# A change to a kernel

A Trainium2 kernel in Tile. Each change is traced through the code before it is run; then its result is given, and at the end why.

## The inputs

From the reference program:

~~~python
D_MODEL = 1024
BATCH = 1
SEQ = 1024
DEPTH = 1
GLA_HEADS = 4
GLA_DK = D_MODEL // (2 * GLA_HEADS)
GLA_DV = D_MODEL // GLA_HEADS
GLA_RANK = 16
GLA_TAU = 16.0
GLA_CHUNK = 64
MLSTM_HEADS = 4
MLSTM_INNER = D_MODEL
MLSTM_DH = MLSTM_INNER // MLSTM_HEADS
MLSTM_CONV = 4
MLSTM_BLOCK = 4
MLSTM_NBLK = MLSTM_INNER // MLSTM_BLOCK
MLSTM_CHUNK = 64
FOX_HEADS = 8
FOX_DH = D_MODEL // FOX_HEADS
FOX_QBLOCK = 128
N_BRANCH = 3
D_FF = ((8 * D_MODEL // 3 + 255) // 256) * 256
FFN_CONV = 3
EPS = 1e-6
IN_SPLITS = (
    GLA_HEADS * GLA_DK, GLA_HEADS * GLA_DK, GLA_HEADS * GLA_DV, GLA_RANK, GLA_HEADS * GLA_DV,
    MLSTM_INNER, MLSTM_INNER,
    FOX_HEADS * FOX_DH, FOX_HEADS * FOX_DH, FOX_HEADS * FOX_DH, FOX_HEADS, FOX_HEADS * FOX_DH,
    N_BRANCH * D_MODEL,
)
N_IN = sum(IN_SPLITS)
kernel_name = 'hybrid_gla_mlstm_fox_convffn'
_first_inputs = setup_inputs
_narrow_inputs = setup_inputs
~~~

The reference program's inputs, by name, type and shape:

~~~text
x: float32 [1, 1024, 1024]
norm_mix: float32 [1, 1024]
w_in: float32 [1, 1024, 12312]
b_gate: float32 [1, 3, 1024]
gla_w_lr: float32 [1, 16, 512]
gla_b_lr: float32 [1, 512]
gla_norm: float32 [1, 1024]
mlstm_conv_w: float32 [1, 4, 1024]
mlstm_conv_b: float32 [1, 1024]
mlstm_wq: float32 [1, 256, 4, 4]
mlstm_wk: float32 [1, 256, 4, 4]
mlstm_wv: float32 [1, 256, 4, 4]
mlstm_w_i: float32 [1, 3072, 4]
mlstm_b_i: float32 [1, 4]
mlstm_w_f: float32 [1, 3072, 4]
mlstm_b_f: float32 [1, 4]
mlstm_skip: float32 [1, 1024]
mlstm_norm: float32 [1, 1024]
fox_b_f: float32 [1, 8]
w_branch: float32 [1, 3, 1024, 1024]
w_out: float32 [1, 1024, 1024]
norm_ffn: float32 [1, 1024]
ffn_w_up: float32 [1, 1024, 5632]
ffn_conv_w: float32 [1, 3, 5632]
ffn_conv_b: float32 [1, 5632]
ffn_w_down: float32 [1, 2816, 1024]
norm_final: float32 [1024]
~~~

## The kernel

This version passes the check below. Parts that the changes do not touch are left out, as marked.

~~~python
from contextlib import ExitStack
import concourse.bass as bass
import concourse.tile as tile
from concourse import mybir
F32 = mybir.dt.float32
F32R = mybir.dt.float32r
BF16 = mybir.dt.bfloat16
I32 = mybir.dt.int32
AF = mybir.ActivationFunctionType
ALU = mybir.AluOpType
PSUM = bass.MemoryType.PSUM
P = 128
T = 1024
D = 1024
KT = 8
NFF = 22
# ... lines 17 to 20 left out
for _name, _count in (
    ("nm", 8), ("nf", 8), ("bg", 24), ("blr", 4), ("gn", 8), ("cw", 32), ("cb", 8),
    ("sk", 8), ("mn", 8), ("fw", 132), ("fb", 44), ("gb", 1), ("fxb", 1),
):
    COLS[_name] = _n
# ... lines 26 to 35 stand in the diff
        self.written = set()
        self.const = ctx.enter_context(tc.tile_pool(name="const", bufs=1))
        self.dram = ctx.enter_context(tc.tile_pool(name="dram", bufs=1, space=bass.MemoryType.DRAM))
        self.psa = ctx.enter_context(tc.tile_pool(name="psa", bufs=4, space=PSUM))
        self.psg = ctx.enter_context(tc.tile_pool(name="psg", bufs=4, space=PSUM))
        self.big = ctx.enter_context(tc.tile_pool(name="big", bufs=1, reuse_waits="tile"))
        self.swp = ctx.enter_context(tc.tile_pool(name="swp", bufs=1, reuse_waits="tile"))
    def setup(self):
# ... lines 44 to 53 left out
        self.hb = c.tile([P, 24], F32, name="hb")
        nc.vector.tensor_scalar(self.hb, self.col("bg", 0, 24), 0.5, None, op0=ALU.mult)
# ... lines 56 to 61 left out
        else:
            self.y_d = self.dram.tile([3, KT, P, T], F32, name="y_d")
        self.g_d = self.dram.tile([24, P, T], F32, name="g_d")
# ... lines 65 to 69 left out
        self.x2_d = self.dram.tile([8, P, D], F32, name="x2_d")
# ... lines 71 to 76 left out
    def pg(self):
        return self.psg.tile([P, 512], F32, tag="s", name="pg")
    def slot(self, i, shape, dt, name):
        return self.big.tile(shape, dt, tag=f"b{i}", name=name)
    def pa(self):
        return self.psa.tile([P, 512], F32, tag="a", name="pa")
    def mm(self, out, lhsT, rhs, start, stop, skip=False):
        self.nc.tensor.matmul(out, lhsT=lhsT, rhs=rhs, start=start, stop=stop, skip_group_check=skip)
    def tr(self, out, in_):
        k = in_.shape[0]
        self.nc.tensor.transpose(out=out, in_=in_, identity=self.ident[:k, :k])
    def split(self, src, hi, lo, eng=None):
# ... lines 89 to 134 stand in the diff
                if 2 * h + m not in self.xms:
# ... lines 136 to 164 stand in the diff
        sm = pool.tile([P, 3], F32, tag="sm", name="sm", bufs=4)
        if vec:
            nc.vector.tensor_tensor_reduce(out=junk, in0=x, in1=x, scale=1.0, scalar=0.0, op0=ALU.mult,
                                           op1=ALU.add, accum_out=sm[:, 0:1])
        else:
            nc.scalar.activation(junk, x, AF.Square, accum_out=sm[:, 0:1])
        self.rsqrt(sm[:, 2:3], sm[:, 0:1], 1.0 / D, sm[:, 1:2], 1)
# ... lines 172 to 174 left out
    def turn4(self, xs, k):
        ps = self.pa()
        for i, x in enumerate(xs):
# ... lines 178 to 195 left out
    def put(self, xc, n, i, src, base, eng=None):
        t = self.slot(base[n] + i, [P, 2, 512], F32R, f"x{n}_{i}")
        self.split(src, t[:, 0, :], t[:, 1, :], eng)
        xc.setdefault(n, {})[i] = (t[:, 0, :], t[:, 1, :])
    def blocks1(self, xs, b, pool, gain, xc, base, qpool, qtag):
        nc = self.nc
        t1, b22 = [], []
        for i in range(4):
            ps = self.turn4(xs, i)
            t = pool.tile([P, 512], F32, tag="xs", name="t1", bufs=4)
            nc.vector.scalar_tensor_tensor(out=t, in0=ps, scalar=self.col(gain, i), in1=b[i],
                                           op0=ALU.mult, op1=ALU.subtract)
            t1.append(t)
            self.put(xc, 5, i, t, base)
        yield
        for i in range(4):
            ps = self.turn4(xs, 4 + i)
            q = qpool.tile([P, 512], F32, tag=qtag(i), name=f"b22_{i}")
            nc.scalar.activation(q, ps, AF.Copy, scale=self.col(gain, 4 + i))
            b22.append(q)
            nc.vector.tensor_tensor(out=t1[i], in0=q, in1=t1[i], op=ALU.subtract)
# ... lines 217 to 227 stand in the diff
            self.put(xc, 4, i, b[4 + i], base)
        yield
    def start(self, pool, xc, stream):
        xs = []
        def load(tt):
            x = pool.tile([P, D], F32, tag="x", name="x", bufs=4)
            self.nc.sync.dma_start(out=x, in_=self.a["x"][tt * P:(tt + 1) * P, :])
            return x
        xs = [load(tt) for tt in range(4)]
        self.setup()
        xs = [self.norm(x, pool, i % 2) for i, x in enumerate(xs)]
        b = self.blocks0(xs, pool, "nm")
        xs = [load(tt) for tt in range(4, 8)]
        for i in range(4):
            self.put(xc, 1, i, b[i], MAP_IN)
        next(stream)
# ... lines 244 to 252 stand in the diff
        wm = pool.tile([P, 8, 40], F32, name="wm")
        nc.sync.dma_start(out=wm, in_=self.a["w_misc"])
        wh = pool.tile([P, 8, 40], F32R, name="wmh")
        wl = pool.tile([P, 8, 40], F32R, name="wml")
        self.split(wm, wh, wl)
        glr = pool.tile([16, T], F32, name="glr")
        z = pool.tile([8, T], F32, name="fxz")
        e = pool.tile([8, T], F32, name="fxe")
        for hf in range(2):
            sl = slice(512 * hf, 512 * hf + 512)
            parts = [(n, 4 * kh) for n, kh in (((1, 0), (2, 1)), ((1, 0), (5, 0), (3, 1)))[hf]]
            ps = self.pa()
            for m, (n, k0) in enumerate(parts):
                for i in range(4):
                    xh, xl = xc[n][i]
                    k = k0 + i
                    first, last = m == 0 and i == 0, m == len(parts) - 1 and i == 3
# ... lines 270 to 287 left out
    def mx_post(self, mp, gx, pre):
# ... lines 289 to 307 left out
        for h in range(4):
            bd = mp.tile([P, 2, 2, P], F32, tag="th", name="bd")
# ... lines 310 to 315 left out
            for jj in range(2):
# ... lines 317 to 323 left out
                acc = mp.tile([P, T], F32, tag="acc", name="acc", bufs=2)
# ... lines 325 to 346 left out
                for hf in (1, 0):
                    sl = slice(hf * 512, hf * 512 + 512)
                    th = mp.tile([P, 512], F32, tag="th", name="th")
# ... lines 350 to 380 left out
        gp = mp.tile([40, 512], F32, name="gp")
# ... lines 382 to 407 left out
        ps = self.pa()
# ... lines 409 to 450 left out
        def split2(src, name, bufs, eng=None):
# ... lines 452 to 455 left out
        def load(g):
            h, c = divmod(g, 8)
            qks[g] = qk = pool.tile([P, 4, P], F32, tag="qk", name="qk", bufs=2)
            nc.sync.dma_start(out=qk, in_=self.qk_d[h, c])
            mw = pool.tile([P, 2, P], F32, tag="mw", name="mw", bufs=3)
            nc.sync.dma_start(out=mw, in_=mw_d[c, h].partition_broadcast(P))
            va = pool.tile([P, 258], F32, tag="va", name="va", bufs=3)
            nc.sync.dma_start(out=va, in_=self.mv_d[h, :, c, :])
            mb = mw[:, 0, :]
            nc.gpsimd.tensor_tensor(out=mb, in0=mb, in1=self.mposT, op=ALU.add)
            nc.scalar.activation(mb, mb, AF.Exp, scale=-1.0, bias=rcols[:, 0, c * 4 + h:c * 4 + h + 1])
            mbs[g] = mw
            vas[g] = va
# ... lines 469 to 485 left out
                kh = pool.tile([P, 256], F32R, tag="kh", name="kh", bufs=2)
# ... lines 487 to 568 left out
        side = []
# ... lines 570 to 588 left out
    def tick(self, side):
        for g in list(side):
            if next(g, self) is self:
                side.remove(g)
# ... lines 593 to 604 left out
        def split2(src, name, bufs, eng=None):
# ... lines 606 to 660 left out
        def prep(g):
            qi, ki, dec, _ = halves[g // 4]
            c = g % 4
            t0 = slice(c * P, c * P + 64)
            t1 = slice(c * P + 64, (c + 1) * P)
            kms[g] = km = pool.tile([P, P], F32, tag="km", name="km", bufs=2)
            nc.gpsimd.tensor_scalar(km[:, 0:64], ki[:, t0], dec[:, c, 0:1], None, op0=ALU.mult)
            nc.gpsimd.tensor_copy(out=km[:, 64:128], in_=ki[:, t1])
            if g % 8:
                qx = pool.tile([P, P], F32, tag="qx", name="qx", bufs=2)
                nc.gpsimd.tensor_copy(out=qx[:, 0:64], in_=qi[:, t0])
                nc.gpsimd.tensor_scalar(qx[:, 64:128], qi[:, t1], dec[:, c, 0:1], None, op0=ALU.mult)
                qxs[g] = split2(qx, "qx", 3)
            if g % 8 < 7:
                kss[g] = ks = pool.tile([P, P], F32, tag="ks", name="ks", bufs=2)
                nc.vector.tensor_scalar(ks, km, dec[:, c, 1:2], None, op0=ALU.mult)
# ... lines 677 to 740 left out
        side = [values(0)]
        for _ in prologue(0):
# ... lines 743 to 771 left out
    def fox(self, pool):
        nc = self.nc
        sc = float(128 ** -0.5)
# ... lines 775 to 779 left out
            kh = pool.tile([P, T], F32R, tag="kh", name="kh")
# ... lines 781 to 816 left out
        def probs(u, g):
# ... lines 818 to 831 left out
            for s0 in range(0, n, 512):
# ... lines 833 to 844 left out
                for dst, add in parts:
# ... lines 846 to 848 left out
                    last = sm[:, ns:ns + 1]
# ... lines 850 to 856 left out
        def turn(u, c):
            h, p = u
            hi = pool.tile([P, 2, 256], F32R, tag="pth", name="pth", bufs=2)
            lo = pool.tile([P, 2, 256], F32R, tag="ptl", name="ptl", bufs=2)
# ... lines 861 to 874 left out
        def mix(u, c):
            h, p = u
            vh, vl = vals[h]
            hi, lo = pts.pop((u, c))
# ... lines 879 to 894 left out
        side = []
# ... lines 896 to 906 left out
        for n, u in enumerate(units):
            h, p = u
            nxt = units[n + 1] if n + 1 < len(units) else None
            off = 2 if p == 3 else 0
            steps = max(p + 2, 3)
            for i in range(steps):
                if p == 3 and h < 7:
                    if i == 0:
                        load_k(h + 1)
                    if i == 3:
                        side.append(load_v(h + 1))
# ... lines 918 to 922 left out
                if nxt and off <= i < off + 2:
                    probs(nxt, i - off)
                    if i == off + 1 and n + 2 < len(units):
                        load_q(units[n + 2])
                self.tick(side)
                yield
# ... lines 929 to 935 stand in the diff
        bs = [load(0, i, 0) for i in range(n)]
        for i in range(n):
            self.put(xc, 1, i, bs[i], base)
        yield
        for i in range(n):
            b12 = load(0, i, 1)
            ts[i] = pool.tile([P, 512], F32, tag=f"T{i}", name="T")
            eng.tensor_tensor(out=ts[i], in0=b12, in1=bs[i], op=ALU.subtract)
# ... lines 944 to 955 stand in the diff
            eng.tensor_tensor(out=b, in0=ts[i], in1=b, op=ALU.subtract)
            self.put(xc, 7, i, b, base)
        yield
        for i in range(n):
            self.put(xc, 3, i, load(1, i, 1), base)
        yield
        for i in range(n):
            b = load(1, i, 0)
# ... lines 964 to 972 stand in the diff
            nc.sync.dma_start(out=th, in_=self.g_d[8 * b + j][:, sl])
            if y is not None:
                t = pool.tile([P, 512], F32, tag="mt", name="mt", bufs=2)
                nc.vector.tensor_tensor(out=t, in0=x, in1=y, op=ALU.add)
                x = t
            o = mg[j][:, sl]
# ... lines 979 to 985 stand in the diff
            mh[j] = self.slot(2 * j, [P, T], F32R, f"mh{j}")
            ml[j] = self.slot(2 * j + 1, [P, T], F32R, f"ml{j}")
            for hf in range(2):
                sl = slice(512 * hf, 512 * hf + 512)
# ... lines 990 to 1007 stand in the diff
    def prod(self, bank, w, x, start):
        wh, wl = w
        n = len(x)
        for k in range(n):
            ks = slice(k * P, (k + 1) * P)
            xh, xl = x[k]
# ... lines 1014 to 1077 stand in the diff
            dst = outs(m)[:, 512 * hf:512 * hf + 512]
            if y is None:
                nc.scalar.copy(out=dst, in_=x)
            else:
                nc.vector.tensor_tensor(out=dst, in0=x, in1=y, op=ALU.add)
        return post
    def to_dram(self, kinds):
        nc, st = self.nc, self.stp
        def post(m, hf, x, y):
            kind, dst, arg = kinds[m]
            sl = slice(512 * hf, 512 * hf + 512)
            t = st.tile([P, 512], F32, tag="st", name="st", bufs=4)
            src = x
            if y is not None:
                nc.vector.tensor_tensor(out=t, in0=x, in1=y, op=ALU.add)
                src = t
            if kind == "raw":
                if y is None:
                    nc.scalar.copy(out=t, in_=x)
            elif kind == "tanh":
                if arg is None:
                    nc.scalar.activation(t, src, AF.Tanh, scale=0.5)
                else:
                    nc.scalar.activation(t, src, AF.Tanh, scale=0.5, bias=arg)
            elif kind == "silu":
                th = st.tile([P, 512], F32, tag="sth", name="sth", bufs=1)
                nc.scalar.activation(th, src, AF.Tanh, scale=0.5)
                nc.vector.scalar_tensor_tensor(out=t, in0=th, scalar=1.0, in1=src, op0=ALU.add, op1=ALU.mult)
            nc.sync.dma_start(out=dst[:, sl], in_=t)
        return post
    def out_mm(self, ps, mh, ml, us, th, i, ks):
        ts_ = slice(th * 512 + i * P, th * 512 + (i + 1) * P)
        for k in ks:
            wh, wl = us[k // 2]
            ws = slice((k % 2) * 256, (k % 2) * 256 + 256)
# ... lines 1113 to 1116 left out
    def out_half(self, th, pool, mh, ml, xs):
        nc, a = self.nc, self.a
        sms = []
        for i in range(4):
# ... lines 1121 to 1124 left out
            sms.append(pool.tile([P, 8], F32, tag="sm", name="sm", bufs=8))
        for q in range(4):
            sl = slice(q * 256, q * 256 + 256)
            us = self.unit(a["w_out"][2 * q], "wo") + self.unit(a["w_out"][2 * q + 1], "wo")
            first = th == 0 and q == 0
            ps = [(self.pa if first else self.pg)()[:, 0:256] for _ in range(4)]
            for ks in ((range(6), range(6, 8)) if first else ()):
                for i in range(4):
                    self.out_mm(ps[i], mh, ml, us, th, i, ks)
            for i in range(4):
                if not first:
                    self.out_mm(ps[i], mh, ml, us, th, i, range(KT))
                x, sm = xs[i], sms[i]
                nc.vector.tensor_tensor(out=x[:, sl], in0=x[:, sl], in1=ps[i], op=ALU.add)
                junk = pool.tile([P, 256], F32, tag="xs", name="junk", bufs=4)
                nc.scalar.activation(junk, x[:, sl], AF.Square, accum_out=sm[:, q:q + 1])
                if q == 3:
                    nc.sync.dma_start(out=self.x2_d[4 * th + i], in_=x)
                    nc.vector.tensor_reduce(out=sm[:, 4:5], in_=sm[:, 0:4], axis=mybir.AxisListType.X, op=ALU.add)
# ... lines 1144 to 1192 stand in the diff
        sm = pool.tile([P, 3], F32, tag="fsm", name="fsm", bufs=3)
        nc.scalar.activation(junk, x, AF.Square, accum_out=sm[:, 0:1])
        self.rsqrt(sm[:, 2:3], sm[:, 0:1], 1.0 / D, sm[:, 1:2], 1)
        nc.vector.scalar_tensor_tensor(out=x, in0=x, scalar=sm[:, 2:3], in1=nfin, op0=ALU.mult, op1=ALU.mult)
# ... lines 1197 to 1218 stand in the diff
            rp = rows.enter_context(pool("mrow"))
            rcols = rp.tile([P, 3, 32], F32, name="rcols")
            decb = rp.tile([P, 32], F32, name="decb")
            mw_d = k.dram.tile([8, 4, 2, P], F32, name="mw_d")
            gx = rp.tile([P, 8, 8], F32, name="gx")
            mxs = top.enter_context(ExitStack())
            k.mp = mxs.enter_context(pool("mx"))
            def mixers():
                pre = k.pa()
                yield from k.mx_post(k.mp, gx, pre)
                mxs.close()
                with pool("mg") as mp:
                    yield from k.mgate(mp, gx, pre, rcols, decb, mw_d)
                    yield from k.misc(mp, xc)
                with pool("mh") as hp:
                    yield from k.mlstm(hp, rcols, decb, mw_d)
                rows.close()
                with pool("gla") as gp:
                    yield from k.gla(gp)
# ... lines 1238 to 1279 stand in the diff
                pass
            b = k.blocks0(xs, hp, "nf")
            for n in (1, 2):
                for i in range(4):
                    k.put(xc, n, i, b[i + 4 * (n - 1)], MAP_FF)
# ... lines 1285 to 1338 stand in the diff
    f = np.float32
    def kmajor(w, kt):
        return w.reshape(kt, P, w.shape[1]).transpose(1, 0, 2).reshape(P, kt * w.shape[1])
    win = g["w_in"][0]
    units = []
    def fm(c0):
        units.append(kmajor(win[:, c0:c0 + P], 8))
    def tok(w, c0, out):
        for i in range(2):
            out.append(kmajor(w[512 * i:512 * i + 512, c0:c0 + 256], 4))
    misc = np.zeros((D, 40), f)
# ... lines 1350 to 1377 left out
    def put(name, v, i=0):
        v = v.reshape(-1, P)
        cols[:, COLS[name] + i:COLS[name] + i + v.shape[0]] = v.T
# ... lines 1381 to 1399 left out
    up = np.tril(np.ones((P, P), bool), -1)
# ... lines 1401 to 1405 left out
    def bd(w):
# ... lines 1407 to 1436 left out
~~~

## The check

Each version is built for the chip and then run in the instruction-level simulator with its race detector on. The run must end, and the outputs must be finite and agree with the reference within bounds. A version can fail by a data race, a semaphore race, a deadlock, NaN or inf, wrong values, a read of memory that it has not written, or a refusal by the build. The simulator fills memory that was never written with NaN and refuses most reads of bytes that still belong to an earlier tile. Tile gives a tile its slot at its first write; tiles of one tag take their slots in the order in which the code first writes them, while other ready work may be reordered; a deadlock over slots is found when the kernel is built. The race detector takes semaphore waits and drains, with what follows from them, as order. Queue order serves between TensorE's matmuls and transposes, except in the row-tile case below; on another engine it does not order a compute instruction's write after an earlier compute instruction's read, whatever the distance. It also counts as data races, when nothing orders them, two engines on one PSUM bank and 32-partition quadrant, reads included; two matmuls from different row tiles of one tiling mode into one bank and quadrant; and two Pool instructions in which different Q7 cores both read or both write the same 16 partitions, the cores being counted from each operand's start partition. A wait on an engine's compute instruction covers its earlier compute instructions. Most reads of SBUF or PSUM bytes last written under another tensor's name are refused, padding included.

## Change 1, to the kernel above

~~~diff
--- before.py
+++ after.py
@@ -26,10 +26,46 @@
     _n += _count
 NCOLS = _n
 U_MX, U_MZ, U_GLA, U_FOX, U_GATE = 0, 8, 16, 40, 72
-MAP_IN = {1: 0, 5: 4, 2: 8, 6: 12, 7: 16, 3: 20, 4: 24}
-MAP_FF = {1: 16, 5: 20, 2: 24, 6: 0, 3: 4, 7: 8, 4: 12}
-MAP_DN = {1: 16, 5: 20, 2: 24, 6: 0, 7: 8, 3: 4, 4: 12}
+MAP_IN = {1: 0, 5: 4, 6: 8, 2: 12, 7: 16, 3: 20, 4: 24}
+MAP_FF = {1: 16, 2: 20, 5: 24, 6: 0, 7: 4, 3: 8, 4: 12}
 DN_CHUNKS = (6, 8, 8)
+class Job:
+    def __init__(self, src1, src2, xc, post, name, nk=4, done=None, wide=False, acc=None):
+        self.src, self.xc, self.post, self.name, self.nk = (src1, src2), xc, post, name, nk
+        self.done, self.wide, self.acc = done, wide, acc
+        self.raw, self.w, self.after = None, {}, {}
+def products(jobs, lead=0):
+    prev = None
+    head = []
+    for n, j in enumerate(jobs):
+        if n < lead:
+            head.append(j)
+            yield j, 1
+            yield j, 2
+            if n < lead - 1:
+                continue
+            for i, h in enumerate(head):
+                yield h, 5
+                if i:
+                    yield head[i - 1], 3
+                yield h, 6
+                if i:
+                    yield head[i - 1], 4
+                yield h, 7
+            prev = j
+            continue
+        yield j, 1
+        yield j, 5
+        if prev is not None:
+            yield prev, 3
+        yield j, 6
+        if prev is not None:
+            yield prev, 4
+        yield j, 2
+        yield j, 7
+        prev = j
+    yield prev, 3
+    yield prev, 4
 class Kern:
     def __init__(self, ctx, tc, a):
         self.ctx, self.tc, self.nc, self.a = ctx, tc, tc.nc, a
@@ -89,46 +125,35 @@
         self.nc.scalar.copy(out=hi, in_=src)
         (eng or self.nc.vector).tensor_tensor(out=lo, in0=src, in1=hi.bitcast(F32), op=ALU.subtract)
     def unit(self, src, name="w"):
-        raw = self.swp.tile([P, T], F32, tag="raw", name=f"{name}_raw", bufs=3)
+        raw = self.swp.tile([P, T], F32, tag="raw", name=f"{name}_raw", bufs=4)
         self.nc.sync.dma_start(out=raw, in_=src)
         out = []
         for i in range(2):
-            hi = self.swp.tile([P, 512], F32R, tag="sh", name=f"{name}h", bufs=5)
-            lo = self.swp.tile([P, 512], F32R, tag="sl", name=f"{name}l", bufs=5)
+            hi = self.swp.tile([P, 512], F32R, tag="sh", name=f"{name}h", bufs=4)
+            lo = self.swp.tile([P, 512], F32R, tag="sl", name=f"{name}l", bufs=4)
             self.split(raw[:, 512 * i:512 * i + 512], hi, lo)
             out.append((hi, lo))
         return out
-    def gemm(self, src, xh, xl, name="w"):
-        w = self.unit(src, name)
-        ps = [self.pg() for _ in range(2)]
-        for k in range(KT):
-            wh, wl = w[k // 4]
-            ks = slice((k % 4) * P, (k % 4) * P + P)
-            for n, (w_, x) in enumerate(((wh, xh[k]), (wh, xl[k]), (wl, xh[k]))):
-                for hf in range(2):
-                    self.mm(ps[hf], w_[:, ks], x[:, hf * 512:hf * 512 + 512],
-                            start=(k == 0 and n == 0), stop=(k == KT - 1 and n == 2))
-        return ps
     def rsqrt(self, out, ss, scale, tmp, n):
         nc = self.nc
         nc.vector.tensor_scalar(tmp, ss, scale, EPS, op0=ALU.mult, op1=ALU.add)
         nc.gpsimd.tensor_tensor(out=out, in0=tmp, in1=self.mhalf[:, :n], op=ALU.pow)
-    def pair(self, u, xc, kinds, name, keys, early=False):
+    def pair(self, u, xc, kinds, name, keys):
         w = self.a["w_in"]
-        yield from self.strassen(w[u], w[u + 1], xc, self.to_dram(kinds), name, None, early)
-        self.written.update(keys)
+        return Job(w[u], w[u + 1], xc, self.to_dram(kinds), name, done=lambda: self.written.update(keys))
     def stream(self, xc):
         def gla(h, part):
             u0 = U_GLA + 6 * h
             if part == 0:
-                yield from self.pair(u0, xc, [("raw", self.gq_d[h], None), ("raw", self.gk_d[h], None)], "gqk",
-                                     [("gq", h), ("gk", h)], h == 0)
+                yield self.pair(u0, xc, [("raw", self.gq_d[h], None), ("raw", self.gk_d[h], None)], "gqk",
+                                [("gq", h), ("gk", h)])
             else:
-                yield from self.pair(u0 + 2, xc, [("raw", self.gv_d[2 * h + i], None) for i in range(2)], "gv",
-                                     [("gv", 2 * h), ("gv", 2 * h + 1)])
-                yield from self.pair(u0 + 4, xc, [("silu", self.r_d[2 * h + i], None) for i in range(2)], "gr",
-                                     [("gr", 2 * h), ("gr", 2 * h + 1)])
+                yield self.pair(u0 + 2, xc, [("raw", self.gv_d[2 * h + i], None) for i in range(2)], "gv",
+                                [("gv", 2 * h), ("gv", 2 * h + 1)])
+                yield self.pair(u0 + 4, xc, [("silu", self.r_d[2 * h + i], None) for i in range(2)], "gr",
+                                [("gr", 2 * h), ("gr", 2 * h + 1)])
         yield from gla(0, 0)
+        yield from gla(1, 0)
         self.xms = {}
         for h in range(4):
             def dst(m, h=h):
@@ -136,29 +161,25 @@
                     self.xms[2 * h + m] = self.mp.tile([P, T], F32, tag="xm", name="xm", bufs=3)
                 return self.xms[2 * h + m]
             w = self.a["w_in"]
-            yield from self.strassen(w[U_MX + 2 * h], w[U_MX + 2 * h + 1], xc, self.to_tiles(dst), "mx")
-            self.written.update([("mx", 2 * h), ("mx", 2 * h + 1)])
+            yield Job(w[U_MX + 2 * h], w[U_MX + 2 * h + 1], xc, self.to_tiles(dst), "mx",
+                      done=lambda h=h: self.written.update([("mx", 2 * h), ("mx", 2 * h + 1)]))
         for h in range(4):
-            yield from self.pair(U_MZ + 2 * h, xc, [("silu", self.z_d[2 * h + i], None) for i in range(2)], "mz",
-                                 [("z", 2 * h), ("z", 2 * h + 1)])
+            yield self.pair(U_MZ + 2 * h, xc, [("silu", self.z_d[2 * h + i], None) for i in range(2)], "mz",
+                            [("z", 2 * h), ("z", 2 * h + 1)])
         for h in range(4):
-            if h:
+            if h > 1:
                 yield from gla(h, 0)
             yield from gla(h, 1)
         for h in range(8):
             u0 = U_FOX + 4 * h
-            yield from self.pair(u0, xc, [("raw", self.fq_d[h], None), ("raw", self.fk_d[h], None)], "fqk",
-                                 [("fq", h), ("fk", h)])
-            yield from self.pair(u0 + 2, xc, [("raw", self.fv_d[h], None), ("tanh", self.fo_d[h], None)], "fvo",
-                                 [("fv", h), ("fo", h)])
-        for m in range(0, 22, 2):
-            yield from self.pair(U_GATE + m, xc,
-                                 [("tanh", self.g_d[m + i], self.hb[:, m + i:m + i + 1]) for i in range(2)], "gate",
-                                 [("g", m), ("g", m + 1)])
-    def last_pair(self, xc):
-        m = 22
-        yield from self.pair(U_GATE + m, xc,
-                             [("tanh", self.g_d[m + i], self.hb[:, m + i:m + i + 1]) for i in range(2)], "gate", [])
+            yield self.pair(u0, xc, [("raw", self.fq_d[h], None), ("raw", self.fk_d[h], None)], "fqk",
+                            [("fq", h), ("fk", h)])
+            yield self.pair(u0 + 2, xc, [("raw", self.fv_d[h], None), ("tanh", self.fo_d[h], None)], "fvo",
+                            [("fv", h), ("fo", h)])
+        for m in range(0, 24, 2):
+            yield self.pair(U_GATE + m, xc,
+                            [("tanh", self.g_d[m + i], self.hb[:, m + i:m + i + 1]) for i in range(2)], "gate",
+                            [("g", m), ("g", m + 1)])
     def norm(self, x, pool, vec):
         nc = self.nc
         junk = pool.tile([P, D], BF16, tag="xs", name="junk", bufs=4)
@@ -217,11 +238,11 @@
             self.put(xc, 6, i, t1[i], base)
         yield
         for i in range(4):
-            self.put(xc, 3, i, b22[i], base)
-        yield
-        for i in range(4):
             nc.gpsimd.tensor_tensor(out=b[i], in0=t1[i], in1=b[i], op=ALU.subtract)
             self.put(xc, 7, i, b[i], base)
+        yield
+        for i in range(4):
+            self.put(xc, 3, i, b22[i], base)
         yield
         for i in range(4):
             nc.gpsimd.tensor_tensor(out=b[4 + i], in0=b[4 + i], in1=t1[i], op=ALU.subtract)
@@ -244,9 +265,10 @@
         xs = [self.norm(x, pool, i % 2) for i, x in enumerate(xs)]
         for i in range(4):
             self.put(xc, 2, i, b[4 + i], MAP_IN, self.nc.gpsimd if i < 2 else None)
+        for _ in range(3):
+            next(stream)
         for n, _ in enumerate(self.blocks1(xs, b, pool, "nm", xc, MAP_IN, pool, lambda i: f"q{i}")):
-            next(stream)
-            if n == 0:
+            for _ in range(1 if n < 2 else 2):
                 next(stream)
     def misc(self, pool, xc):
         nc = self.nc
@@ -929,7 +951,7 @@
     def combos(self, pool, n, block, xc, base, eng):
         nc = self.nc
         def load(kh, i, hf):
-            t = pool.tile([P, 512], F32, tag="yb", name="yb", bufs=5)
+            t = pool.tile([P, 512], F32, tag="yb", name="yb", bufs=4)
             nc.sync.dma_start(out=t, in_=block(kh, i, hf))
             return t
         ts = [None] * n
@@ -944,12 +966,12 @@
             self.put(xc, 5, i, ts[i], base)
         yield
         for i in range(n):
-            self.put(xc, 2, i, load(1, i, 0), base)
-        yield
-        for i in range(n):
             b22 = load(1, i, 1)
             eng.tensor_tensor(out=ts[i], in0=b22, in1=ts[i], op=ALU.subtract)
             self.put(xc, 6, i, ts[i], base)
+        yield
+        for i in range(n):
+            self.put(xc, 2, i, load(1, i, 0), base)
         yield
         for i in range(n):
             b = load(0, i, 0)
@@ -964,9 +986,10 @@
             eng.tensor_tensor(out=b, in0=b, in1=ts[i], op=ALU.subtract)
             self.put(xc, 4, i, b, base)
         yield
-    def merge_pair(self, pool, n, b, p, mg, xc):
+    def merge_job(self, env, n, b, p, xc):
         nc, a = self.nc, self.a
         def post(m, hf, x, y):
+            pool, mg = env["pool"], env["mg"]
             j = 2 * p + m
             sl = slice(512 * hf, 512 * hf + 512)
             th = pool.tile([P, 512], F32, tag="gth", name="gth", bufs=2)
@@ -979,7 +1002,7 @@
             nc.vector.scalar_tensor_tensor(out=th if n else o, in0=th, scalar=1.0, in1=x, op0=ALU.add, op1=ALU.mult)
             if n:
                 nc.gpsimd.tensor_tensor(out=o, in0=o, in1=th, op=ALU.add)
-        return self.strassen(a["w_br"][8 * b + 2 * p], a["w_br"][8 * b + 2 * p + 1], xc, post, "br")
+        return Job(a["w_br"][8 * b + 2 * p], a["w_br"][8 * b + 2 * p + 1], xc, post, "br", wide=True)
     def merged_split(self, mg, js, mh, ml):
         nc = self.nc
         for j in js:
@@ -990,18 +1013,9 @@
                 nc.scalar.activation(mh[j][:, sl], mg[j][:, sl], AF.Copy, scale=0.5)
                 nc.vector.scalar_tensor_tensor(out=ml[j][:, sl], in0=mg[j][:, sl], scalar=0.5,
                                                in1=mh[j][:, sl].bitcast(F32), op0=ALU.mult, op1=ALU.subtract)
-    def strassen_lead(self, src, xc, post, s1, name="w"):
-        nc, wp = self.nc, self.swp
-        r = wp.tile([P, T], F32, tag="raw", name=f"{name}_raw", bufs=3)
-        nc.sync.dma_start(out=r, in_=src)
-        ba = self.pg()
-        self.prod(ba, self.wsplit(r[:, 0:512], "a11"), xc[1], True)
-        nc.scalar.copy(out=s1, in_=ba)
-        self.prod(ba, self.wsplit(r[:, 512:1024], "a12"), xc[2], False)
-        post(0, 0, ba, None)
     def wsplit(self, a, nm):
-        hi = self.swp.tile([P, 512], F32R, tag="sh", name=f"{nm}h", bufs=5)
-        lo = self.swp.tile([P, 512], F32R, tag="sl", name=f"{nm}l", bufs=5)
+        hi = self.swp.tile([P, 512], F32R, tag="sh", name=f"{nm}h", bufs=4)
+        lo = self.swp.tile([P, 512], F32R, tag="sl", name=f"{nm}l", bufs=4)
         n = a.shape[1]
         self.split(a, hi[:, 0:n], lo[:, 0:n])
         return hi, lo
@@ -1014,64 +1028,100 @@
             self.mm(bank, wh[:, ks], xh, start and k == 0, False, True)
             self.mm(bank, wh[:, ks], xl, False, False, True)
             self.mm(bank, wl[:, ks], xh, False, k == n - 1, True)
-    def strassen(self, src1, src2, xc, post, name="w", s1=None, early=False, nk=4):
-        nc, wp = self.nc, self.swp
-        H = P * nk
+    def load_w(self, job):
+        H = P * job.nk
         raw = []
-        for s in (src1, src2):
-            r = wp.tile([P, T], F32, tag="raw", name=f"{name}_raw", bufs=3)
-            nc.sync.dma_start(out=r[:, 0:2 * H] if len(s.shape) == 2 else
-                              r[:, 0:2 * H].rearrange("p (j t) -> p j t", t=P), in_=s)
+        for src in job.src:
+            r = self.swp.tile([P, T], F32, tag="raw", name=f"{job.name}_raw", bufs=4)
+            self.nc.sync.dma_start(out=r[:, 0:2 * H] if len(src.shape) == 2 else
+                                   r[:, 0:2 * H].rearrange("p (j t) -> p j t", t=P), in_=src)
             raw.append(r)
-        a11, a12, a21, a22 = (raw[i][:, H * k:H * k + H] for i in range(2) for k in range(2))
-        lead = s1 is not None
+        job.raw = [raw[i][:, H * k:H * k + H] for i in range(2) for k in range(2)]
+    def prep(self, job, p):
+        a11, a12, a21, a22 = job.raw
+        H = P * job.nk
         def comb(a, b, op, nm):
-            t = wp.tile([P, 512], F32, tag="ws", name=nm, bufs=3)[:, 0:H]
-            nc.gpsimd.tensor_tensor(out=t, in0=a, in1=b, op=op)
+            t = self.swp.tile([P, 512], F32, tag="ws", name=nm, bufs=3)[:, 0:H]
+            self.nc.gpsimd.tensor_tensor(out=t, in0=a, in1=b, op=op)
             return t
-        def keep(bank, nm):
-            t = wp.tile([P, 512], F32, tag="sc", name=nm, bufs=4)
-            nc.scalar.copy(out=t, in_=bank)
+        if p == 1:
+            src = a11
+        elif p == 2:
+            src = a12
+        elif p == 4:
+            src = a22
+        elif p == 5:
+            src = job.sum1 = comb(a21, a22, ALU.add, "sum1")
+        elif p == 6:
+            src = job.sum2 = comb(job.sum1, a11, ALU.subtract, "sum2")
+        elif p == 7:
+            src = comb(a11, a21, ALU.subtract, "sum3")
+        else:
+            src = comb(a12, job.sum2, ALU.subtract, "sum4")
+        job.w[p] = self.wsplit(src, f"w{p}")
+    def compute(self, job, p):
+        nc, post, acc = self.nc, job.post, job.acc
+        x = job.xc[p]
+        def bank():
+            return self.pa() if job.wide else self.pg()
+        def keep(b, nm):
+            t = self.swp.tile([P, 512], F32, tag="sc", name=nm, bufs=4)
+            nc.scalar.copy(out=t, in_=b)
             return t
-        if not lead:
-            ba = self.pg()
-            self.prod(ba, self.wsplit(a11, "a11"), xc[1], True)
-            s1 = keep(ba, "s1")
-            yield
-        bc = self.pg()
-        sum1 = comb(a21, a22, ALU.add, "sum1")
-        self.prod(bc, self.wsplit(sum1, "sum1"), xc[5], True)
-        s5 = keep(bc, "s5")
-        yield
-        if not lead:
-            self.prod(ba, self.wsplit(a12, "a12"), xc[2], False)
-            post(0, 0, ba, None)
-            yield
-        bb = self.pg()
-        sum2 = comb(sum1, a11, ALU.subtract, "sum2")
-        self.prod(bb, self.wsplit(sum2, "sum2"), xc[6], True)
-        nc.vector.tensor_tensor(out=s1, in0=s1, in1=bb, op=ALU.add)
-        yield
-        def p3():
-            sum4 = comb(a12, sum2, ALU.subtract, "sum4")
-            self.prod(bc, self.wsplit(sum4, "sum4"), xc[3], False)
-            post(0, 1, s1, bc)
-        if early:
-            p3()
-            yield
-        bd = self.pg()
-        sum3 = comb(a11, a21, ALU.subtract, "sum3")
-        self.prod(bd, self.wsplit(sum3, "sum3"), xc[7], True)
-        s7 = keep(bd, "s7")
-        nc.gpsimd.tensor_tensor(out=s7, in0=s5, in1=s7, op=ALU.add)
-        yield
-        if not early:
-            p3()
-            yield
-        self.prod(bd, self.wsplit(a22, "a22"), xc[4], False)
-        post(1, 1, s1, s7)
-        post(1, 0, s1, bd)
-        yield
+        if p == 1:
+            job.x = self.pg()
+        elif p == 5:
+            job.z = bank()
+        elif p == 2:
+            job.y = bank()
+        b = {1: "x", 6: "x", 7: "x", 4: "x", 5: "z", 3: "z", 2: "y"}[p]
+        b = getattr(job, b)
+        self.prod(b, job.w.pop(p), x, p in (1, 5, 2))
+        if acc is not None:
+            if p == 1 or p == 2:
+                acc(0, 0, b)
+            elif p == 6 or p == 3:
+                acc(0, 1, b)
+            elif p == 7:
+                acc(1, 1, job.z)
+                acc(1, 1, b)
+            elif p == 4:
+                acc(1, 0, b)
+        elif p == 1:
+            job.s1 = keep(b, "s1")
+        elif p == 5:
+            job.s5 = keep(b, "s5")
+        elif p == 6:
+            job.u2 = keep(b, "u2")
+        elif p == 2:
+            post(0, 0, job.s1, b)
+        elif p == 3:
+            post(0, 1, job.u2, b)
+        elif p == 7:
+            post(1, 1, job.s5, b)
+        elif p == 4:
+            post(1, 0, b, None)
+        if p == 4 and job.done is not None:
+            job.done()
+        for f in job.after.get(p, ()):
+            f()
+    def gemms(self, jobs, lead=0):
+        seq = products(jobs, lead)
+        due = []
+        while True:
+            while len(due) <= AHEAD:
+                nxt = next(seq, None)
+                if nxt is None:
+                    break
+                job, p = nxt
+                if job.raw is None:
+                    self.load_w(job)
+                self.prep(job, p)
+                due.append(nxt)
+            if not due:
+                return
+            self.compute(*due.pop(0))
+            yield
     def to_tiles(self, outs):
         nc = self.nc
         def post(m, hf, x, y):
@@ -1144,49 +1194,46 @@
                     self.rsqrt(sm[:, 6:7], sm[:, 4:5], 1.0 / D, sm[:, 5:6], 1)
                     nc.vector.tensor_scalar(x, x, sm[:, 6:7], None, op0=ALU.mult)
             yield
-    def ffn_up(self, pool, xc, leads):
+    def ffn_jobs(self, xc, tiles, bg):
         nc, a = self.nc, self.a
-        for j in range(NFF):
-            yield
-            ua = pool.tile([P, T], F32, tag="u", name="ua", bufs=4)
-            ug = pool.tile([P, T], F32, tag="u", name="ug", bufs=4)
-            s1 = None
-            if j < len(leads):
-                s1, c11 = leads[j]
-                nc.vector.tensor_copy(out=ua[:, 0:512], in_=c11)
-            for _ in self.strassen(a["w_up"][j], a["w_up"][NFF + j], xc, self.to_tiles(lambda m: (ua, ug)[m]), "up", s1,
-                                   j == 0):
-                if j == NFF - 1:
-                    yield
+        def act(j, pool, ua, ug):
             cs = []
             for u, m in ((ua, j), (ug, NFF + j)):
-                c = pool.tile([P, T], F32, tag="c", name="c", bufs=4)
+                c = pool().tile([P, T], F32, tag="c", name="c", bufs=3)
                 nc.scalar.activation(c, u, AF.Identity, scale=self.col("fw", 88 + m), bias=self.col("fb", m))
+                yield
                 for tap in range(2):
                     s = 2 - tap
                     nc.vector.scalar_tensor_tensor(out=c[:, s:], in0=u[:, :T - s], scalar=self.col("fw", 44 * tap + m),
                                                    in1=c[:, s:], op0=ALU.mult, op1=ALU.add)
+                    yield
                 cs.append(c)
             ca, cg = cs
-            th = pool.tile([P, T], F32, tag="fth", name="fth", bufs=1)
+            th = pool().tile([P, T], F32, tag="fth", name="fth", bufs=1)
             nc.scalar.activation(th, cg, AF.Tanh, scale=0.5)
+            yield
             nc.vector.scalar_tensor_tensor(out=cg, in0=th, scalar=1.0, in1=cg, op0=ALU.add, op1=ALU.mult)
+            yield
             nc.vector.scalar_tensor_tensor(out=ca, in0=cg, scalar=0.5, in1=ca, op0=ALU.mult, op1=ALU.mult)
             nc.sync.dma_start(out=self.f_d[j], in_=ca)
-    def down_pair(self, p, k0, nk, acc, xc):
+            yield
+        for j in range(NFF):
+            us = {}
+            def dst(m, j=j, us=us):
+                if m not in us:
+                    us[m] = tiles(j, m)
+                return us[m]
+            def done(j=j, us=us):
+                bg.append(act(j, lambda: tiles.pool, us[0], us[1]))
+            yield Job(a["w_up"][j], a["w_up"][NFF + j], xc, self.to_tiles(dst), "up", done=done, wide=True)
+    def down_job(self, p, k0, nk, acc, xc):
         nc = self.nc
-        def post(m, hf, x, y):
+        def add(m, hf, b):
             o = acc[2 * p + m][:, 512 * hf:512 * hf + 512]
-            if y is None:
-                nc.vector.tensor_tensor(out=o, in0=o, in1=x, op=ALU.add)
-            else:
-                last = k0 + nk == NFF
-                eng = nc.vector if last or y.tensor.name.startswith("pg") else nc.gpsimd
-                eng.tensor_tensor(out=o, in0=o, in1=y, op=ALU.add)
-                (nc.vector if last else nc.gpsimd).tensor_tensor(out=o, in0=o, in1=x, op=ALU.add)
+            nc.vector.tensor_tensor(out=o, in0=o, in1=b, op=ALU.add)
         src = [self.f_d[k0:k0 + nk, :, (2 * p + m) * P:(2 * p + m + 1) * P].rearrange("j p t -> p j t")
                for m in range(2)]
-        return self.strassen(src[0], src[1], xc, post, "dn", nk=nk // 2)
+        return Job(src[0], src[1], xc, None, "dn", nk=nk // 2, wide=True, acc=add)
     def finish(self, pool, x, tt, nfin):
         nc = self.nc
         junk = pool.tile([P, D], BF16, tag="junk", name="junk")
@@ -1197,22 +1244,53 @@
         nc.sync.dma_start(out=self.a["out"][tt * P:(tt + 1) * P, :], in_=x)
 LEADS = 2
 PRO = 1
-FIN = 3
-LAGD = 6
-LAG = 6
 RATE = 10
 MLX = 3
 NX = 110
+AHEAD = 2
+ORDER = (1, 5, 6, 2, 7, 3, 4)
 def body(tc, stop=None, **a):
     def pool(name, side=None, **kw):
         return tc.tile_pool(name=name, bufs=1, side=side, reuse_waits="tile", **kw)
+    def hook(job, gen):
+        for p in ORDER:
+            job.after.setdefault(p, []).append(lambda: next(gen))
     with ExitStack() as ctx:
         k = Kern(ctx, tc, a)
         stage = ctx.enter_context(ExitStack())
+        right = ctx.enter_context(ExitStack())
+        order = (1, 0, 2)
+        xc = {}
+        xcs = [{} for _ in order]
+        mrg = {}
+        def merge_combos(b, dst):
+            return k.combos(mrg["pool"], 4, lambda kh, i, hf: k.y_d[b, 4 * kh + i][:, 512 * hf:512 * hf + 512], dst,
+                            MAP_IN, k.nc.vector)
+        last_in = []
+        def all_jobs():
+            prev = None
+            for job in k.stream(xc):
+                prev = job
+                yield job
+            for n, b in enumerate(order):
+                prev_last = prev
+                jobs = [k.merge_job(mrg, n, b, p, xcs[n]) for p in range(4)]
+                last_in.append((prev_last, n, b))
+                for job in jobs:
+                    prev = job
+                    yield job
+        mh, ml = {}, {}
+        def watched():
+            jobs = list(all_jobs())
+            for last, n, b in last_in:
+                hook(last, Lazy(lambda b=b, n=n: merge_combos(b, xcs[n])))
+            for i, p in enumerate((1, 5, 6)):
+                jobs[-1].after.setdefault(p, []).append(
+                    lambda i=i: k.merged_split(mrg["mg"], (2 * i, 2 * i + 1), mh, ml))
+            yield from jobs
         with ExitStack() as top:
             k.stp = stage.enter_context(pool("stp", side="right"))
-            xc = {}
-            stream = k.stream(xc)
+            stream = k.gemms(watched(), LEADS)
             with pool("start") as sp:
                 k.start(sp, xc, stream)
             rows = top.enter_context(ExitStack())
@@ -1238,42 +1316,57 @@
                 with pool("fox") as fp:
                     yield from k.fox(fp)
             mix = mixers()
-            for n, _ in enumerate(stream):
+            for n in range(12, 12 + 7 * 45):
+                next(stream)
                 next(mix, None)
                 if n >= NX and n % RATE == RATE - 1 or n >= 300:
                     next(mix, None)
             for _ in mix:
                 pass
-        right = ctx.enter_context(ExitStack())
-        mh, ml = {}, {}
-        order = (1, 0, 2)
         with pool("mrg") as gp:
-            def merge_combos(b, dst):
-                return k.combos(gp, 4, lambda kh, i, hf: k.y_d[b, 4 * kh + i][:, 512 * hf:512 * hf + 512], dst, MAP_IN,
-                                k.nc.vector)
-            xcs = [{} for _ in order]
-            due = [(28 * n + i + LAG, n) for n in range(3) for i in range(7)]
-            gens = [merge_combos(b, xcs[n]) for n, b in enumerate(order)]
-            clock = [0]
-            def tick():
-                while due and due[0][0] <= clock[0]:
-                    next(gens[due.pop(0)[1]])
-                clock[0] += 1
-            for _ in k.last_pair(xc):
-                tick()
+            mrg["pool"] = gp
+            while ("g", 23) not in k.written:
+                next(stream)
             stage.close()
             gr = right.enter_context(pool("mg", side="right"))
-            mg = [gr.tile([P, T], F32, name=f"mg{j}") for j in range(8)]
-            for n, b in enumerate(order):
-                for p in range(4):
-                    for i, _ in enumerate(k.merge_pair(gp, n, b, p, mg, xcs[n])):
-                        tick()
-                        if n == 2 and p == 3 and i < 3:
-                            k.merged_split(mg, (2 * i, 2 * i + 1), mh, ml)
+            mrg["mg"] = mg = [gr.tile([P, T], F32, name=f"mg{j}") for j in range(8)]
+            for _ in stream:
+                pass
             k.merged_split(mg, (6, 7), mh, ml)
         right.close()
-        xc, leads = {}, []
+        xc = {}
         lp = right.enter_context(pool("lead", side="right"))
+        bg = []
+        class Tiles:
+            pool = None
+            def __call__(self, j, m):
+                if m == 0 and j < LEADS:
+                    return lp.tile([P, T], F32, name=f"ua{j}")
+                return self.pool.tile([P, T], F32, tag="u", name="u", bufs=4)
+        tiles = Tiles()
+        chunks, k0 = [], 0
+        for nk in DN_CHUNKS:
+            chunks.append((k0, nk))
+            k0 += nk
+        xcs = [{} for _ in chunks]
+        acc, dn = [], {}
+        def down_combos(c, dst):
+            k0, nk = chunks[c]
+            return k.combos(dn["pool"], nk // 2,
+                            lambda kh, i, hf: a["w_dn"][k0 + kh * (nk // 2) + i][:, 512 * hf:512 * hf + 512],
+                            dst, MAP_FF, k.nc.vector if c else k.nc.gpsimd)
+        def ffn():
+            jobs = list(k.ffn_jobs(xc, tiles, bg))
+            last = jobs[-1]
+            for c, (k0, nk) in enumerate(chunks):
+                hook(last, Lazy(lambda c=c: down_combos(c, xcs[c])))
+                for p in range(4):
+                    jobs.append(k.down_job(p, k0, nk, acc, xcs[c]))
+                    if c == len(chunks) - 1:
+                        jobs[-1].done = lambda p=p: dn["done"].extend((2 * p, 2 * p + 1))
+                last = jobs[-1]
+            return jobs
+        stream = k.gemms(ffn(), LEADS)
         with pool("oh") as hp:
             xs = []
             for _ in k.out_half(0, hp, mh, ml, xs):
@@ -1285,54 +1378,48 @@
             xs = []
             for _ in k.out_half(1, hp, mh, ml, xs):
                 pass
-            for j in range(LEADS):
-                s1 = lp.tile([P, 512], F32, name=f"s1_{j}")
-                c11 = lp.tile([P, 512], F32, name=f"c11_{j}")
-                def post(m, hf, x, y, c11=c11):
-                    k.nc.scalar.copy(out=c11, in_=x)
-                k.strassen_lead(a["w_up"][j], xc, post, s1, "up")
-                leads.append((s1, c11))
+            for _ in range(2 * LEADS):
+                next(stream)
             for _ in k.blocks1(xs, b, hp, "nf", xc, MAP_FF, hp, lambda i: f"q{i}"):
                 pass
+        def background():
+            for g in list(bg):
+                if next(g, bg) is bg:
+                    bg.remove(g)
+                    counts[0] += 1
+        counts = [0]
         with pool("ffn") as fp:
-            k0, chunks = 0, []
-            for nk in DN_CHUNKS:
-                chunks.append((k0, nk))
-                k0 += nk
-            def down_combos(c, dst):
-                k0, nk = chunks[c]
-                return k.combos(dp, nk // 2, lambda kh, i, hf: a["w_dn"][k0 + kh * (nk // 2) + i][:, 512 * hf:512 * hf + 512],
-                                dst, MAP_DN, k.nc.vector if c else k.nc.gpsimd)
-            clock, due, gens, xcs = [0], [], [], []
-            def tick():
-                while due and due[0][0] <= clock[0]:
-                    next(gens[due.pop(0)[1]])
-                clock[0] += 1
-            for j, _ in enumerate(k.ffn_up(fp, xc, leads)):
-                if j == LEADS:
+            tiles.pool = fp
+            while counts[0] < NFF:
+                if counts[0] == LEADS and "pool" not in dn:
                     right.close()
-                    dp = right.enter_context(pool("dn", side="right"))
-                    xcs = [{} for _ in chunks]
-                    gens = [down_combos(c, xcs[c]) for c in range(len(chunks))]
-                    due = [(28 * c + i + LAGD, c) for c in range(len(chunks)) for i in range(7)]
-                if j > NFF - 1:
-                    tick()
+                    dn["pool"] = right.enter_context(pool("dn", side="right"))
+                    for i in range(2):
+                        acc.append(dn["pool"].tile([P, D], F32, name=f"acc{i}"))
+                        k.nc.sync.dma_start(out=acc[i], in_=k.x2_d[i])
+                next(stream)
+                for _ in range(4 if counts[0] + len(bg) == NFF else 1):
+                    background()
         with pool("dn2") as ep:
             nfin = ep.tile([P, D], F32, name="nfin")
-            acc = []
-            for i in range(8):
+            for i in range(2, 8):
                 acc.append(ep.tile([P, D], F32, name=f"acc{i}"))
                 k.nc.sync.dma_start(out=acc[i], in_=k.x2_d[i])
             k.nc.sync.dma_start(out=nfin, in_=a["norm_final"].partition_broadcast(P))
-            for c, (k0, nk) in enumerate(chunks):
-                for p in range(4):
-                    for i, _ in enumerate(k.down_pair(p, k0, nk, acc, xcs[c])):
-                        tick()
-                        if c == 2 and p and i in (FIN, FIN + 1):
-                            n = 2 * p - 2 + i - FIN
-                            k.finish(ep, acc[n], n, nfin)
-            for n in (6, 7):
+            dn["done"] = []
+            for _ in stream:
+                if dn["done"]:
+                    n = dn["done"].pop(0)
+                    k.finish(ep, acc[n], n, nfin)
+            for n in dn["done"]:
                 k.finish(ep, acc[n], n, nfin)
+class Lazy:
+    def __init__(self, make):
+        self.make, self.gen = make, None
+    def __next__(self):
+        if self.gen is None:
+            self.gen = self.make()
+        return next(self.gen)
 def layout(inputs):
     import numpy as np
     g = {n: np.asarray(v) for n, v in inputs.items()}
~~~

### Trace

1. Hunks in order.
 - Maps: slots `b0..b27` are reassigned. `Job` and `products` are new and define the product order.
 - `unit`/`wsplit`: `raw` goes 3 to 4, `sh`/`sl` go 5 to 4, `gemm` is removed.
 - `pair`/`stream` build Jobs; the gate jobs become 12, and `last_pair` goes.
 - `blocks1`/`start`: 7 is put before 3, with new `next(stream)` counts.
 - `combos`: `yb` goes 5 to 4, 6 before 2.
 - `merge_job` uses `env`. `strassen` becomes `load_w`/`prep`/`compute`/`gemms`, touching tags `ws`, `sc` and the `psg`/`psa` banks.
 - `ffn_jobs`, `down_job`: `c` goes 4 to 3, `acc` is added to directly.
 - `body`: one stream with hooks for combos and `merged_split`; `lead`, `dn` and `dn2` pools are rearranged.

2. Arithmetic. Bank x takes products 1, 6, 7, 4, with `start` true only for `p in (1, 5, 2)`. After 1 it holds P1 (kept as `s1`), after 6 P1+P6 (kept as `u2`), after 7 that plus P7, after 4 that plus P4. C11 = s1+P2. C12 = u2+(P5+P3). C22 = s5+x. C21 = x. The removed code formed the same sums: s1+bb, then s7 = s5+P7, and bd = P7+P4. Only the first matmul of each bank carries `first_mm`, as the Trainium skill's PSUM page asks of an accumulation group. Each post has at most one PSUM tensor input. Closed.

3. Do the slots suffice? Under `products`, job n+1 begins while job n still owes 3 and 4.
 - psg, narrow jobs: x0, z0 and x1 are live when z1 comes; y0 was released by `post(0, 0, ...)`. Peak is 4 of 4, given slots taken from those free.
 - `ws`: sum2 of n, sum1 of n+1 and sum4 of n make 3 of 3.
 - `sc`: s1', s5' and u2 are three; u2 is released by product 3 before u2'.
 - `sh`/`sl`: `while len(due) <= AHEAD` leaves three prepared, of 4. `out_half` takes four from two `unit` calls, and the FFN stream has prepared nothing yet.
 - `raw`: two jobs, 4 of 4.
 Closed.

4. Start-up. The `next(stream)` right after xc[1] is put computes (j0,1); the three `next(stream)` calls compute (j0,2), (j1,1), (j1,2), with xc[1] and xc[2] put. The `blocks1` stages then give (j0,5) after 5 is put; (j0,6) after 6; (j0,7), (j1,5) after 7; (j0,3), (j1,6) after 3; (j0,4), (j1,7) after 4. Every operand exists by then. That makes 12 computes.

5. The main loop adds 7*45 = 315, for 327. Jobs: 2+4+4+10+16+12 = 48. The last gate job, index 47, starts at compute 12+7*45+1 = 328, after `mrg["pool"] = gp`. At 327 the unfinished keys are gates 20 to 23. What the mixers wait on is in left-out lines; the loop `for _ in mix` comes after every fox and gla key is set.

6. `stage.close()` comes when `("g", 23)` is written, at the last gate's product 4. Before it, merge job 0 has computed 1, 5 and 6 only, which keep and do not post. So `env["mg"]` is not read before it is set. Product 2, the first post, follows. Closed.

7. Combos hooks. After last-job product p, `combos` puts the new xc[p] into the slots that product p just left, in order 1, 5, 6, 2, 7, 3, 4. The next job asks for 1 and 5 before last 3, and 6 before last 4; those are already put. There are seven yields for seven calls. Closed.

8. The other hook:
`for i, p in enumerate((1, 5, 6)):` with `k.merged_split(mrg["mg"], (2 * i, 2 * i + 1), mh, ml)` on `jobs[-1]`, the merge job n=2, p=3. Slots: js (0,1) use b0..b3, left by xc[1]; (2,3) use b4..b7, left by xc[5]; (4,5) use b8..b11, left by xc[6], since `MAP_IN` now has 6 at 8. Slots are right.
 Are the values final? `mg[0]`, `mg[1]` come from job p=0, and `mg[2]`, `mg[3]` from p=1, finished inside job p=2. `mg[4]` and `mg[5]` come from job p=2, whose 3 and 4 are delayed into job p=3: the order is
 (J3,1), (J3,5), (J2,3), (J3,6), (J2,4), (J3,2), (J3,7), (J3,3), (J3,4).
 `for f in job.after.get(p, ()): f()` runs inside `compute(J3, 6)`, before (J2,4). AHEAD advances only `load_w` and `prep`; `due.pop(0)` keeps the compute order.

9. What (J2,4) still owes: `post(1, 0, b, None)`, so m=1, hf=0, j = 2*2+1 = 5, sl = 0:512. With n=2 its end is `nc.gpsimd.tensor_tensor(out=o, in0=o, in1=th, op=ALU.add)` on `mg[5][:, 0:512]`. That is branch 2's contribution for 128 features over 512 tokens. `merged_split` has already read that region into `mh[5]` and `ml[5]`. Is it split again? The final call covers only `(6, 7)`. The late add is therefore lost to `out_half`, which consumes `mh`/`ml` alone. In `mg[4]`, both halves are done: (J2,2) and (J2,3) precede. `mg[5]` hf=1 was added by (J2,7), also earlier.
 Is it a race or an unwritten read? No: the region holds branches 1 and 0, finite, and Tile orders the later Pool write after the reads. The result is a deterministic missing term.

10. FFN phase, briefly. `tiles` puts ua0 and ua1 in `lead`; `right.close()` waits for `counts[0] == LEADS`, and the second and third acts end several steps apart, so 2 is met. The last act has 9 yields and ends on its tenth call, by (dn0,7); `acc[2]` is first used by down job 1, after `dn2` opens. In `down_job`, product 7 adds z while it holds P5 only, and product 3 adds P5+P3: right.

11. Space. `swp` stays at 46 KiB (16+8+8+6+8, before 12+10+10+6+8). The `ffn` plus `dn` pair: c saves 4, `yb` saves 2, two `acc` tiles cost 8, net +2 KiB. `lead` keeps 8 KiB, and `mrg` shrinks by 2. The total with const and the start pool cannot be formed from the printed lines; the growth is small.

12. Weighing: nothing found stops the build or the run. The certain fault is step 8's: 512 tokens lose one of three branches in one eighth of the merged features before `w_out`, which enters the residual and everything after. That far exceeds rounding. The forecast is a finished run with finite, wrong outputs.

Verdict before the run: it gives wrong values (chance of passing: 4 in 100).

### Result

The version deadlocked.

~~~text
DeadlockException: Deadlock detected!
Tile yb_15293 (needed by I-15294, InstDMACopy from kernel.py::955) is waiting for a slot of tag 'yb' (without tag= or offset=, a tile's tag is its name) of pool 'mrg' (bufs=4); all of that tag's slots are held by yb_15252, yb_15254, yb_15256, yb_15258.
Tile gth_15759 (needed by I-15760, InstDMACopy from kernel.py::996) is waiting for a slot of tag 'gth' (without tag= or offset=, a tile's tag is its name) of pool 'mrg' (bufs=2); all of that tag's slots are held by gth_15673, gth_15696.
Tile w1h_15656 (needed by I-15658, InstTensorCopy from kernel.py::125) is waiting for a slot of tag 'sh' of pool 'swp' (bufs=4); all of that tag's slots are held by w2h_15577, w5h_15451, w6h_15518, w7h_15597.
Tile sum3_15782 (needed by I-15783, InstTensorTensor from kernel.py::1045) is waiting for a slot of tag 'ws' of pool 'swp' (bufs=3); all of that tag's slots are held by sum1_15678, sum2_15722, sum4_15701.
Tile br_raw_15805 (needed by I-15806, InstDMACopy from kernel.py::1036) is waiting for a slot of tag 'raw' of pool 'swp' (bufs=4); all of that tag's slots are held by br_raw_15406, br_raw_15652, br_raw_15654, br_raw_15803.
If the tiles on a line above must be live at the same time, raise bufs= for their tag or give some of them another tag.
  line 1520, in kernel: with tile.TileContext(nc) as tc:
~~~

## Trying a fix

The message's first line is the root: `yb_15293` of pool `mrg` waits while `yb_15252`, `yb_15254`, `yb_15256` and `yb_15258` hold all four slots. In `combos` with n=4, `bs = [load(0, i, 0) for i in range(n)]` takes four. Each stays live until `in0=b12, in1=bs[i]` reads it, and `b12 = load(0, i, 1)` needs a fifth slot first. The change of `yb` from 5 to 4 set this off. The `gth`, `sh`, `ws` and `raw` lines are likely the merge jobs stalled behind it. A repair must supply the first `b12` a place; loading it straight into `T{i}` does so without the fifth buffer, and mends `down_combos` with n=4 too. Separately, step 8's early split stands: `mg[5]` must be split after (J2,4), so its hook moves from product 6 to 2.

~~~diff
--- before.py
+++ after.py
@@ -961,7 +961,7 @@
         yield
         for i in range(n):
-            b12 = load(0, i, 1)
             ts[i] = pool.tile([P, 512], F32, tag=f"T{i}", name="T")
-            eng.tensor_tensor(out=ts[i], in0=b12, in1=bs[i], op=ALU.subtract)
+            nc.sync.dma_start(out=ts[i], in_=block(0, i, 1))
+            eng.tensor_tensor(out=ts[i], in0=ts[i], in1=bs[i], op=ALU.subtract)
             self.put(xc, 5, i, ts[i], base)
         yield
@@ -1285,5 +1285,5 @@
             for last, n, b in last_in:
                 hook(last, Lazy(lambda b=b, n=n: merge_combos(b, xcs[n])))
-            for i, p in enumerate((1, 5, 6)):
+            for i, p in enumerate((1, 5, 2)):
                 jobs[-1].after.setdefault(p, []).append(
                     lambda i=i: k.merged_split(mrg["mg"], (2 * i, 2 * i + 1), mh, ml))
~~~

The second `combos` stage now asks for no `yb`, so four slots cover its peak, and the in-place subtract matches ones already used. The moved hook follows (J2,4), and b8 to b11 are free since (J3,6). No pool grows. The open risks are the `ffn` and `dn` space total, 2 KiB above the passing version, and a second slot deadlock in the FFN part, which the scheduler may not have reached. The counts recounted there fit, so a pass is somewhat likelier. Chance of passing: 66 in 100.

The patched version passed the check.

The pass confirms that the two hunks together suffice; the patched version was not run on a chip. The `T{i}` load cures the slot fault for the check and keeps `bufs=4` for `yb`. It gives up loading `b12` ahead of the last reader of the previous `T{i}`; `bufs=5` would be another place. No run tested the hook's move to product 2 alone, so the wrong values stay an argument from the code.

## Why change 1 failed

A load cannot wait for a slot that only its own consumer releases. The rule comes from the message, and the count from the code. Before the change five `yb` slots protected these lines: `b12` took the fifth, and each subtraction then freed two, its `b12` and its `bs[i]`.

The second fault, which no run showed, has its own rule: a split into `mh` and `ml` has to follow the last add into the same part of `mg`.

On a chip. The build stops while the instructions are being ordered, so no program exists and nothing reaches a chip.

The trace in hindsight. Step 3 headed itself with slot sufficiency and counted `ws`, `sc`, `sh` and `raw`, but not `yb`, though step 1 had noted it going from 5 to 4. Step 7 walked the seven stages of `combos` and checked their order, their operand slots and their yields, which hold, but not the `yb` tiles they load, and step 11 used the same cut only as saved space. Step 12's "nothing found stops the build" rested on those omissions.

Steps 8 and 9 stand by the printed code, but the build stopped before any values could be compared. The patched version lacks the early split: `for i, p in enumerate((1, 5, 2)):` places the third split after the previous job's product 4. Even so, the deadlock comes first.

To carry over. When a change lowers `bufs` of a tag, count, at each new first write of the tag, the tiles of that tag whose last reader is still to come. If every reader that could free one of them needs the new tile, directly or through other work, the tag needs a slot for each of them and one more for the new tile.
